# A change to a kernel

A Trainium2 kernel in raw Bass for eight cores. Each change is traced through the code before it is run; then its result is given, and at the end why.

## The inputs

From the reference program:

~~~python
D_MODEL = 1024
BATCH = 1
SEQ = 512
DEPTH = 2
N_HEADS = 16
D_NOPE = 64
D_V = 64
D_CQ = 256
D_CKV = 128
IDX_HEADS = 8
IDX_DIM = 64
TOPK_MAX = 256
Q_BLOCK = 128
W_IN_COLS = D_CQ + D_CKV + IDX_DIM + IDX_HEADS
CONV_WIDTH = 31
D_FF = 4 * D_MODEL
NUM_BUCKETS = 32
MAX_EXACT = 16
MAX_DISTANCE = 128
EPS = 1e-6
N_ATTN_LAYERS = (DEPTH + 1) // 2
N_CONV_LAYERS = DEPTH // 2
kernel_name = "dsa_conformer_interleaved_hybrid"
_drawn_inputs = setup_inputs
def setup_inputs(seed: int = 0) -> dict:
    key = jax.random.key(seed)
    ks = iter(jax.random.split(key, 32))
    nrm = lambda shape, scale: jax.random.normal(next(ks), shape, jnp.float32) * scale
    gain = lambda shape: 1.0 + 0.05 * jax.random.normal(next(ks), shape, jnp.float32)
    nA, nB, D = N_ATTN_LAYERS, N_CONV_LAYERS, D_MODEL
    return {
        "x": nrm((BATCH, SEQ, D), 1.0),
        "norm_mix": gain((DEPTH, D)),
        "norm_mlp": gain((DEPTH, D)),
        "norm_final": gain((D,)),
        "rel_bias": nrm((NUM_BUCKETS, N_HEADS), 0.5),
        "attn_w_in": nrm((nA, D, W_IN_COLS), D ** -0.5),
        "attn_q_norm": gain((nA, D_CQ)),
        "attn_kv_norm": gain((nA, D_CKV)),
        "attn_kidx_norm": gain((nA, IDX_DIM)),
        "attn_w_qidx": nrm((nA, D_CQ, IDX_HEADS * IDX_DIM), D_CQ ** -0.5),
        "attn_w_uq": nrm((nA, D_CQ, N_HEADS * D_NOPE), D_CQ ** -0.5),
        "attn_w_uk": nrm((nA, D_CKV, N_HEADS, D_NOPE), D_CKV ** -0.5),
        "attn_w_uv": nrm((nA, D_CKV, N_HEADS, D_V), D_CKV ** -0.5),
        "attn_w_o": nrm((nA, N_HEADS * D_V, D), (N_HEADS * D_V) ** -0.5),
        "conv_w_pw1": nrm((nB, D, 2 * D), D ** -0.5),
        "conv_b_pw1": nrm((nB, 2 * D), 0.02),
        "conv_w_dw": nrm((nB, CONV_WIDTH, D), CONV_WIDTH ** -0.5),
        "conv_b_dw": nrm((nB, D), 0.02),
        "conv_ln_g": gain((nB, D)),
        "conv_ln_b": nrm((nB, D), 0.02),
        "conv_w_pw2": nrm((nB, D, D), D ** -0.5),
        "conv_b_pw2": nrm((nB, D), 0.02),
        "mlp_w_up": nrm((DEPTH, D, D_FF), D ** -0.5),
        "mlp_w_down": nrm((DEPTH, D_FF, D), D_FF ** -0.5),
    }
def setup_inputs(seed=0):
    import zlib
    import numpy as np
    out = dict(_drawn_inputs(seed))
    spreads = {}
    factors = {'attn_kv_norm': 3.133,
     'conv_b_pw1': 6.557,
     'conv_b_dw': 3.889,
     'conv_ln_b': 7.811,
     'conv_b_pw2': 4.455,
     'conv_ln_g': 3.833}
    for name, (base, spread) in spreads.items():
        noise = np.random.default_rng([zlib.crc32(name.encode()), seed]).standard_normal(out[name].shape)
        drawn = base * np.exp(spread * noise) if base else spread * noise
        out[name] = __import__('jax').numpy.asarray(drawn.astype(out[name].dtype))
    for name, factor in factors.items():
        out[name] = (out[name] * factor).astype(out[name].dtype)
    return out
~~~

## The kernel

This version passes the check below. Parts that the changes do not touch are left out, as marked.

~~~python
from contextlib import ExitStack
import concourse.bass as bass
from concourse import mybir
from concourse.alu_op_type import AluOpType as ALU
F32 = mybir.dt.float32
ACT = mybir.ActivationFunctionType
AXIS = mybir.AxisListType
CORES = 8
P = 128
SEQ, D, D_FF = 512, 1024, 4096
KT = D // P
HEADS, D_HEAD = 16, 64
D_CQ, D_CKV = 256, 128
IDX_HEADS, IDX_DIM = 8, 64
W_IN = D_CQ + D_CKV + IDX_DIM + IDX_HEADS
KW_COLS = IDX_DIM + IDX_HEADS
Q_COLS = KW_COLS + D_CQ
G_QN, G_KIN, G_PLACES = KT, KT + 2, 16
TOPK = min(256, SEQ // 4)
# ... lines 20 to 26 stand in the diff
KB = SEQ // P
# ... lines 28 to 34 stand in the diff
GROUPS = D_FF // FF
C_WO, C_MLP0 = 0, 4
C_PW1 = C_MLP0 + 8 * GROUPS
C_PW2 = C_PW1 + 8
C_MLP1 = C_PW2 + 4
CHUNKS = C_MLP1 + 8 * GROUPS
RING, EARLY = 18, 10
def mlp_chunk(layer, kind, j):
    first = (C_MLP0, C_MLP1)[layer]
    if kind == "up":
        return first + (4 * j if j < 2 else 8 * j - 8)
    return first + min(8 * j + 12, 8 * GROUPS - 4 * (GROUPS - j))
V_MIX0, V_MLP0, V_MIX1, V_MLP1, V_QN, V_BDW, V_LNG, V_LNB, V_DW = 0, 8, 16, 24, 32, 34, 42, 50, 58
# ... lines 48 to 54 stand in the diff
ACT_TAPS = BATCH * ACT_BATCHES
VECTOR_BATCHES = tuple(range(ACT_TAPS, TAPS, BATCH))
V_STEPS = 2 * len(VECTOR_BATCHES) - 1
HALF = KT // 2
PAUSES = {"first inputs": 8, "exponentials": 2,
          "first probabilities": 0, "deviations": 5, "gated rows": 14, "second pointwise sums": 8,
          "attention's sums": 6, "first MLP's sums": 4}
def program(nc, first_in, own_x, causal, vectors, rel_bias, buckets, w_qidx, w_uq, w_uk, w_uv,
            b_pw2, norm_final, weights, out):
    rev_dram = nc.dram_tensor("reversed_bias", (HEADS, REV), F32, kind="Internal")
    ctx = ExitStack()
    with ctx:
# ... lines 67 to 71 left out
        attn_b = sb("attn_b", [P, 4096])
        sa = sb("sa", [P, 4096])
        sc = sb("sc", [P, 5120])
        x = sb("x", [ROWS, D])
        vec = sb("vec", [P, V_ALL])
        ident = sb("ident", [P, P])
        ones = sb("ones", [P, P])
        pick, small = sb("pick", [ROWS, P]), sb("small", [P, 240])
        ps = ctx.enter_context(nc.psum_tensor("ps", [P, 8, 512], F32))
        def tiles(ap, n):
            return ap.rearrange("p (k n) -> p k n", n=n)
        attn_a = ring[:, EARLY:RING, :].rearrange("p c n -> p (c n)")
        band = tiles(attn_a[0:ROWS, 0:HEADS * BAND], BAND)
        ckv = tiles(attn_a[:, 3584:4096], P)
        lg = tiles(attn_a[0:ROWS, 4096:4096 + HEADS * SEQ], SEQ)
        val = tiles(attn_a[:, 12288:16384], HEADS * D_HEAD)
        xin = tiles(attn_a[:, 4096:4096 + KT * (SEQ + W_IN)], SEQ + W_IN)
        xkT, win = xin[:, :, 0:SEQ], xin[:, :, SEQ:SEQ + W_IN]
        gain = attn_a[:, 4096 - G_PLACES:4096]
        wqidx, wuq = tiles(attn_a[:, 12288:13312], 512), tiles(attn_a[:, 13312:15360], 1024)
        def newest_first(ap):
            last = ap[:, ap.shape[1] - 1:ap.shape[1]]
            return bass.AP(tensor=last.tensor, offset=last.offset, ap=[last.ap[0], [-1, ROWS]])
        wuk, wuv = tiles(attn_b[:, 0:1024], P), attn_b[:, 1024:2048]
# ... lines 96 to 108 stand in the diff
        relu_own, relu_halo = tiles(attn_b[:, 0:1024], 512), tiles(attn_b[:, 1024:1536], 256)
        hid_own = [attn_b[:, 1536 + 512 * b:2048 + 512 * b] for b in range(2)]
        hid_halo = [attn_b[:, 2560 + 256 * b:2816 + 256 * b] for b in range(2)]
        xg = tiles(sc[:, 1024:1792], ROWS)
        h3T = tiles(sc[:, 1792:2560], ROWS)
        glu_own, glu_halo = tiles(sc[:, 2560:3072], 256), tiles(sc[:, 3072:3328], P)
        gate = sc[:, 3328:3712].rearrange("p (b m n) -> p b m n", b=2, n=ROWS)
        uT, conv, dev, dsq = tiles(sc[:, 4096:4864], ROWS), sc[:, 0:512], sc[:, 512:1024], sc[:, 1024:1536]
        act_taps, tap_sums, products = ([t[:, 512 * i:512 * i + 512].rearrange("p (m j n) -> p m j n", m=2, n=OWN) for i in r]
                                        for t, r in ((attn_b, range(ACT_PLACES)), (attn_b, range(ACT_PLACES, ACT_PLACES + 2)),
                                                     (sa, range(2))))
        z, sz, squares = sc[:, 2560:3072], sc[:, 3072:3584], sc[:, 2560:3584]
        x3g = tiles(sc[:, 1536:2048], OWN)
# ... lines 122 to 128 stand in the diff
        isum, nmax, sums = (small[0:ROWS, 56 + 16 * i:72 + 16 * i] for i in range(3))
        rsum = tiles(sc[0:ROWS, 704:960], P)
        ms, rr = [small[0:ROWS, 120 + i:121 + i] for i in range(4)], [small[0:ROWS, 124 + i:125 + i] for i in range(4)]
        ms3 = [small[0:OWN, 222 + i:223 + i] for i in range(2)]
        mean, rr2, rr_parts = small[:, 128:192], small[:, 232:234], small[0:ROWS, 234:236]
        inv, root, step = (sc[:, 1536 + OWN * i:1536 + OWN * i + OWN] for i in range(3))
        inv10, root10, step10 = (small[:, 192 + i:193 + i] for i in range(3))
# ... lines 136 to 142 stand in the diff
         halo_mm, chain, glu_mm, glu_own_rdy, glu_halo_rdy, gate_rdy, u_rdy, ut_mm, tap, mean_mm, dev_rdy, dsq_rdy,
         var_mm, z_rdy, silu_rdy, table_rdy, act_taps_rdy, conv_rdy, val_mm, val_rdy, inv_rdy, root_rdy,
         ones_rdy, y_rdy, nfin_in, batch_summed, parts_rdy, pick_rdy, pick_mm, rr2_rdy) = (
# ... lines 146 to 152 stand in the diff
                "rc_rdy", "pt_mm", "pt_rdy", "pv_mm", "o_rdy", "ot_mm", "rt_rdy", "x_rdy", "ss_rdy", "rr_rdy",
                "used", "xt_mm", "xg_rdy", "relu_rdy", "hid_rdy", "ht_mm",
                "halo_mm", "chain", "glu_mm", "glu_own_rdy", "glu_halo_rdy", "gate_rdy", "u_rdy", "ut_mm", "tap", "mean_mm",
                "dev_rdy", "dsq_rdy", "var_mm", "z_rdy", "silu_rdy", "table_rdy", "act_taps_rdy",
                "conv_rdy", "val_mm", "val_rdy", "inv_rdy", "root_rdy", "ones_rdy", "y_rdy", "nfin_in",
                "batch_summed", "parts_rdy", "pick_rdy", "pick_mm", "rr2_rdy"))
        x_in = [sem(f"x_in{i}") for i in range(len(X_PARTS))]
        ring_in = [sem(f"ring_in{i}") for i in range(RING)]
        def col(v, k=0):
            return vec[:, v + k:v + k + 1]
# ... lines 163 to 175 left out
        def slot_free(sp, c):
            if c >= RING:
                sp.wait_ge(used, c - RING + 1)
            elif c >= EARLY + 6:
                sp.wait_ge(pv_mm, HEADS // 2)
            elif c >= EARLY + 2:
                sp.wait_ge(pt_mm, 4 * (c - EARLY - 1))
            elif c >= EARLY:
                sp.wait_ge(kT_mm, 1)
                sp.wait_ge(bias_added, HEADS)
        block = ctx.enter_context(nc.Block())
        @block.sync
        def _(sp):
            for i, (first, end) in enumerate(X_PARTS):
                places = slice(G_PLACES + (SEQ + W_IN) * first if first else 0, G_PLACES + (SEQ + W_IN) * end)
# ... lines 191 to 202 stand in the diff
                slot_free(sp, c)
                sp.dma_start(at(c), weights[c]).then_inc(ring_in[c % RING], 16)
            load(0)
            sp.wait_ge(rev_rdy, 1)
            sp.dma_start(rev_dram.ap(), revs).then_inc(rev_out, 16)
            load(1)
            load(2)
            sp.wait_ge(rev_out, 16)
            skewed = bass.AP(tensor=rev_dram, offset=0, ap=[[1, ROWS], [REV, HEADS], [1, BAND]])
            sp.dma_start(band[:, :, :], skewed).then_inc(band_in, 16)
            for c in range(3, CHUNKS):
                load(c)
                if c == C_MLP0 + 12:
                    sp.wait_ge(x_rdy, 2)
                    sp.dma_start(bp2, b_pw2).then_inc(bias_in, 16)
                    sp.dma_start(nfin, norm_final.to_broadcast([OWN, D])).then_inc(nfin_in, 16)
            sp.wait_ge(y_rdy, 2)
            sp.dma_start(out, y).then_inc(out_done, 16)
            sp.wait_ge(out_done, 16)
        @block.gpsimd
        def _(pool):
            pool.memset(ident[:, :], 0.0).then_inc(const_rdy, 1)
            pool.memset(ones[:, :], 1.0).then_inc(const_rdy, 1)
# ... lines 226 to 232 stand in the diff
                    pool.wait_ge(steps[0], steps[1])
                link(pool.tensor_tensor(y, v, exponent[:, 0:v.shape[1]], ALU.pow))
# ... lines 235 to 258 stand in the diff
                pool.tensor_tensor(lg[:, h, NEAR:SEQ], lg[:, h, NEAR:SEQ], band[:, h, :], ALU.subtract).then_inc(bias_added, 1)
        @block.scalar
        def _(act):
            roots = [0]
            def square_root(dst, src):
                roots[0] += 1
                act.wait_ge(inv_rdy, roots[0])
                act.activation(dst, src, ACT.Sqrt).then_inc(root_rdy, 1)
            def load_table(function):
                tables[0] += 1
                act.activation(small[:, 231:232], ones[:, 0:1], function).then_inc(table_rdy, 1)
                act.wait_ge(table_rdy, tables[0])
            tables = [0]
            act.wait_ge(const_rdy, 2)
            load_table(ACT.Exp)
            for k in range(KT):
# ... lines 275 to 281 stand in the diff
                               scale=gain[:, G_QN + n:G_QN + n + 1]).then_inc(cqT_rdy, 1)
            act.wait_ge(kid_mm, 2)
            for half in range(2):
                act.activation(kidT[IDX_DIM * half:IDX_DIM * half + IDX_DIM, 256:512], ps[0:IDX_DIM, 1, 0:256], ACT.Copy).then_inc(
                    kid_rdy, 1)
            act.activation(wT, newest_first(ps[IDX_DIM:KW_COLS, 1, 0:256]), ACT.Copy).then_inc(wT_rdy, 1)
# ... lines 288 to 335 stand in the diff
            def exponential(t):
                act.wait_ge(nm_rdy, t + 1)
                act.activation(lg[:, t, :], lg[:, t, :], ACT.Exp, scale=-1.0, bias=nmax[:, t:t + 1],
                               accum_out=sums[:, t:t + 1]).then_inc(ex_rdy, 1)
            for h in range(HEADS - 4):
                take_logits(h)
            for i in range(KB):
                act.wait_ge(val_mm, i + 1)
                act.activation(val[:, i, 0:512], ps[:, 2 + i % 2, :], ACT.Copy).then_inc(val_rdy, 1)
            take_logits(HEADS - 4)
            take_logits(HEADS - 3)
            exponential(0)
            take_logits(HEADS - 2)
            exponential(1)
            take_logits(HEADS - 1)
            for t in range(2, HEADS + 2):
# ... lines 352 to 354 left out
                if h >= 0:
# ... lines 356 to 358 left out
                    act.activation(pT[:, h % 4, :], ps[:, h % 2, 0:KB * ROWS], ACT.Copy).then_inc(pt_rdy, 1)
            def norm_stat(n, rows):
                act.wait_ge(x_rdy, 2 * n + 2)
                act.activation(squares[0:rows, :] if n else junk[0:rows, :], x[0:rows, :], ACT.Square, scale=D ** -0.5,
                               accum_out=ms[n][0:rows, :]).then_inc(ss_rdy, 1)
# ... lines 364 to 396 left out
            def scale_rows(g):
# ... lines 398 to 401 left out
                act.activation(glu_own[:, g % 2, :], ps[:, g % 2, 0:256], ACT.Copy, scale=rr2[:, 0:1]).then_inc(glu_own_rdy, 1)
            def gates(g):
# ... lines 404 to 406 left out
                for m in range(2):
                    act.activation(gate[:, g % 2, m, :], values_and_gates(g)[:, m, 1, :], ACT.Sigmoid,
                                   bias=col(V_PW1 + KT, 2 * g + m)).then_inc(gate_rdy, 1)
            def multiply_taps(g, number):
# ... lines 411 to 413 left out
                for m in range(2):
                    for j in range(BATCH):
                        i = BATCH * number + j
                        last = act.activation(act_taps[batch % ACT_PLACES][:, m, j, :], uT[:, 2 * g + m, i:i + OWN], ACT.Identity,
                                              scale=col(V_DW, TAPS * (2 * g + m) + i), bias=0.0 if i else col(V_BDW, 2 * g + m))
# ... lines 419 to 429 left out
            for half in range(2):
                t = slice(HALF * OWN * half, HALF * OWN * (half + 1))
                act.wait_ge(dev_rdy, half + 1)
                act.activation(dsq[:, t], dev[:, t], ACT.Square, scale=D ** -0.5).then_inc(dsq_rdy, 1)
# ... lines 434 to 436 left out
            for k in range(KT):
                t = slice(OWN * k, OWN * k + OWN)
                act.wait_ge(z_rdy, k // HALF + 1)
                act.activation(sz[:, t], z[:, t], ACT.Silu, scale=col(V_LNG, k), bias=col(V_LNB, k)).then_inc(silu_rdy, 1)
# ... lines 441 to 443 left out
            for half in range(2):
                t = slice(512 * half, 512 * half + 512)
                act.wait_ge(x_rdy, 7 + half)
                act.activation(last_squares[:, half, :], x[0:OWN, t], ACT.Square, scale=D ** -0.5,
                               accum_out=ms3[half]).then_inc(ss_rdy, 1)
            square_root(root10[0:OWN, 0:1], inv10[0:OWN, 0:1])
            act.wait_ge(rr_rdy, 5)
            act.activation(y[:, 512:1024], y[:, 512:1024], ACT.Copy, scale=rr[3][0:OWN, :]).then_inc(y_rdy, 1)
        @block.vector
        def _(dve):
            links = [0]
            def link(ins):
                links[0] += 1
                ins.then_inc(chain, 1)
                dve.wait_ge(chain, links[0])
            roots = [0]
            def inverse_root(dst, v, i, y, t):
                roots[0] += 1
                dve.reciprocal(i, v).then_inc(inv_rdy, 1)
                dve.wait_ge(root_rdy, roots[0])
                link(dve.tensor_tensor(t, y, y, ALU.mult))
                link(dve.tensor_tensor(t, t, v, ALU.mult))
                link(dve.tensor_scalar(t, t, -0.5, 1.5, ALU.mult, ALU.add))
                return dve.tensor_tensor(dst, y, t, ALU.mult)
# ... lines 468 to 471 left out
            dve.memset(ss5[:, 4:5], 1.0).then_inc(ones_rdy, 1)
            dve.memset(ms5[:, 4:5], 1.0).then_inc(ones_rdy, 1)
            dve.memset(rr_parts, 0.0).then_inc(parts_rdy, 1)
            dve.wait_ge(const_rdy, 3)
            dve.tensor_copy(tiles(pick[0:OWN, :], OWN), ident[0:OWN, 0:OWN].unsqueeze(1).to_broadcast([OWN, 2, OWN])).then_inc(
                pick_rdy, 1)
            dve.tensor_copy(tiles(pick[OWN:ROWS, :], HALO),
                            ident[OWN:ROWS, OWN:ROWS].unsqueeze(1).to_broadcast([HALO, 4, HALO])).then_inc(pick_rdy, 1)
            def scale_weights(k, part, done):
                dve.tensor_scalar(win[:, k, part], win[:, k, part], gain[:, k:k + 1], None, ALU.mult).then_inc(done, 1)
            def add_squares(k):
                dve.wait_ge(sqk_rdy, k + 1)
                if k >= 2:
                    dve.wait_ge(ssum_add, k - 1)
                dve.tensor_tensor(ssum, ssum if k >= 2 else sqk[:, 0, :], sqk[:, k % 2, :], ALU.add).then_inc(ssum_add, 1)
            for k in range(KT):
                dve.wait_ge(x_in[X_PART[k]], 16)
                scale_weights(k, slice(0, Q_COLS), win_rdy)
                if k < KT - 1:
                    scale_weights(k, slice(Q_COLS, W_IN), ckvw_rdy)
                if k >= 2:
                    add_squares(k - 1)
            add_squares(KT - 1)
            dve.wait_ge(kid_mm, 1)
# ... lines 496 to 523 stand in the diff
                dve.match_replace(score, m8, score, TAKEN).then_inc(taken, 1)
                dve.wait_ge(taken, 2 * r + 2)
            dve.tensor_scalar(score, score, TAKEN, -MASKED, ALU.not_equal, ALU.mult).then_inc(mask_rdy, 1)
            dve.wait_ge(mask_rdy, 1)
            dve.tensor_tensor(score, score, caus, ALU.subtract).then_inc(mask_rdy, 1)
            dve.wait_ge(mask_rdy, 2)
            for t in range(HEADS + 6):
                if t < HEADS:
                    dve.wait_ge(bias_added, t + 1)
                    dve.tensor_tensor_reduce(lg[:, t, :], lg[:, t, :], score, 1.0, 3e38, ALU.add, ALU.min,
                                             nmax[:, t:t + 1]).then_inc(nm_rdy, 1)
                if t in ODD_VALUES:
                    i = KB + ODD_VALUES.index(t)
                    dve.wait_ge(val_mm, i + 1)
                    dve.tensor_copy(val[:, i - KB, 512:1024], ps[:, 6 + i % 2, :]).then_inc(val_rdy, 1)
                if t % 2 == 1 and 3 <= t < HEADS + 3:
# ... lines 540 to 546 left out
                    dve.tensor_copy(tiles(rsum[:, pair % 2, :], D_HEAD), isum[:, two].unsqueeze(2).to_broadcast([ROWS, 2, D_HEAD])).then_inc(
                        rc_rdy, 1)
                if t % 2 == 1 and t >= 7:
# ... lines 550 to 554 left out
                    dve.tensor_tensor(oT[:, pair, :], ps[:, 2 + pair % 2, 0:ROWS], rows_rsum[:, pair % 2, :], ALU.mult).then_inc(
# ... lines 556 to 561 left out
            for half in range(2):
                t = slice(512 * half, 512 * half + 512)
                dve.tensor_tensor(x[0:OWN, t], own_half(half), x[0:OWN, t], ALU.add).then_inc(x_rdy, 1)
            def scaled_tiles(n, dst, rows, gain):
                for half in range(2):
                    dve.wait_ge(xt_mm, 2 * n + half + 1)
                    four = slice(4 * half, 4 * half + 4)
                    dve.tensor_tensor(dst[:, four, :], tiles(ps[:, 2 + half, 0:4 * rows], rows),
                                      vec[:, gain + 4 * half:gain + 4 * half + 4].unsqueeze(2).to_broadcast([P, 4, rows]),
                                      ALU.mult).then_inc(xg_rdy, 1)
# ... lines 572 to 582 left out
            for half in range(2):
                t = slice(512 * half, 512 * half + 512)
                dve.scalar_tensor_tensor(x[0:OWN, t], own_half(half), rr[0][0:OWN, :], x[0:OWN, t], ALU.mult,
                                         ALU.add).then_inc(x_rdy, 1)
# ... lines 587 to 595 left out
            def scale_halo(g):
# ... lines 597 to 599 left out
                dve.tensor_scalar(glu_halo[:, g % 2, :], ps[:, 2 + g % 2, 0:P], rr2[:, 1:2], None, ALU.mult).then_inc(
                    glu_halo_rdy, 1)
            def gate_values(g):
                dve.wait_ge(gate_rdy, 2 * g + 2)
                for m in range(2):
                    dve.scalar_tensor_tensor(uT[:, 2 * g + m, :], values_and_gates(g)[:, m, 0, :], col(V_PW1, 2 * g + m),
                                             gate[:, g % 2, m, :], ALU.add, ALU.mult).then_inc(u_rdy, 1)
                dve.wait_ge(u_rdy, U_STEPS * g + 2)
                rows = uT[:, 2 * g:2 * g + 2, OWN:ROWS]
                dve.tensor_scalar(rows, rows, col(V_HALO), None, ALU.mult).then_inc(u_rdy, 1)
# ... lines 610 to 615 left out
            def multiply(g, number):
                dst = products[number % 2] if number else tap_sums[g % 2]
                i = VECTOR_BATCHES[number]
                dve.tensor_tensor(dst[:, :, 0:min(BATCH, TAPS - i), :], *windows(g, i), ALU.mult).then_inc(tap, 1)
            def add(g, number, after):
                n, total = min(BATCH, TAPS - VECTOR_BATCHES[number]), tap_sums[g % 2]
                dve.wait_ge(tap, V_STEPS * g + after)
                dve.tensor_tensor(total[:, :, 0:n, :], total[:, :, 0:n, :], products[number % 2][:, :, 0:n, :],
                                         ALU.add).then_inc(tap, 1)
            def take_sums(g):
                dve.wait_ge(batch_summed, (ACT_BATCHES + 1) * (g + 1))
                dve.tensor_reduce(tiles(conv, OWN)[:, 2 * g:2 * g + 2, :], unit_sums(g).rearrange("p m j n -> p m n j"), AXIS.X,
                                  ALU.add).then_inc(conv_rdy, 1)
# ... lines 629 to 657 left out
            for half in range(2):
                t = slice(HALF * OWN * half, HALF * OWN * (half + 1))
                dve.tensor_tensor(tiles(dev[:, t], OWN), tiles(conv[:, t], OWN), over(mean, HALF), ALU.subtract).then_inc(
# ... lines 661 to 665 left out
            for half in range(2):
                t = slice(HALF * OWN * half, HALF * OWN * (half + 1))
                zt = tiles(z[:, t], OWN)
                dve.tensor_tensor(zt, tiles(dev[:, t], OWN), over(rstd, HALF), ALU.mult).then_inc(z_rdy, 1)
            dve.wait_ge(used, C_MLP1)
            for half in range(2):
                t = slice(512 * half, 512 * half + 512)
                dve.tensor_tensor(x[0:OWN, t], own_half(half), x[0:OWN, t], ALU.add).then_inc(x_rdy, 1)
# ... lines 674 to 679 left out
            for half in range(2):
                t = slice(512 * half, 512 * half + 512)
                dve.scalar_tensor_tensor(x[0:OWN, t], own_half(half), rr[2][0:OWN, :], x[0:OWN, t], ALU.mult,
                                         ALU.add).then_inc(x_rdy, 1)
            dve.wait_ge(nfin_in, 16)
            for half in range(2):
                t = slice(512 * half, 512 * half + 512)
                dve.wait_ge(x_rdy, 7 + half)
                last = dve.tensor_tensor(y[:, t], x[0:OWN, t], nfin[:, t], ALU.mult)
            link(last)
            dve.wait_ge(ss_rdy, 5)
            link(dve.tensor_tensor(ms3[0], ms3[0], ms3[1], ALU.add))
            row_inverse_root(rr[3][0:OWN, :], ms3[0], OWN).then_inc(rr_rdy, 1)
            dve.wait_ge(rr_rdy, 5)
            dve.tensor_scalar(y[:, 0:512], y[:, 0:512], rr[3][0:OWN, :], None, ALU.mult).then_inc(y_rdy, 1)
        @block.tensor
        def _(pe):
            def keep_clock(pause, bank):
                for _ in range(PAUSES[pause]):
                    pe.matmul(ps[:, bank, 0:P], ones[:, :], ones[:, :], start=True, stop=True)
# ... lines 700 to 706 stand in the diff
                for n in range(2):
                    last = pe.matmul(ps[:, 2 + n, 0:ROWS], win[:, k, KW_COLS + P * n:KW_COLS + P * n + P],
                                     xkT[:, k, SEQ - ROWS:SEQ], start=k == 0, stop=k == KT - 1)
                if k == KT - 1:
                    last.then_inc(cq_mm, 1)
                for half in range(2):
                    last = pe.matmul(ps[0:KW_COLS, half, 0:256], win[:, k, 0:KW_COLS], xkT[:, k, 256 * half:256 * half + 256],
# ... lines 714 to 778 stand in the diff
                        half = slice(64 * e, 64 * e + 64)
                        last = pe.matmul(ps[:, LATENT_BANKS[2 * e + n], ROWS * t:ROWS * t + ROWS], wuk[half, 4 * n + t, :],
                                         qhT[half, 4 * n + t, :], start=True, stop=True)
# ... lines 782 to 790 stand in the diff
                    kb, part = VALUE_ORDER[i]
                    if i % KB >= 2:
                        pe.wait_ge(val_rdy, i - 1)
                    pe.matmul(ps[:, (6 if part else 2) + i % 2, :], ckvT[:, P * kb:P * kb + P], wuv[:, 512 * part:512 * part + 512], start=True,
# ... lines 795 to 801 stand in the diff
                if h >= 2:
                    pe.wait_ge(lg_rdy, h - 1)
                pe.matmul(ps[0:ROWS, 6 + h % 2, :], qlT[:, h, :], ckvT, start=True, stop=True).then_inc(lg_mm, 1)
            def values(pair):
                pe.wait_ge(pt_rdy, 2 * pair + 2)
                if pair >= 2:
                    pe.wait_ge(o_rdy, pair - 1)
                for k in range(KB):
                    for e in range(2):
                        h = 2 * pair + e
                        last = pe.matmul(ps[D_HEAD * e:D_HEAD * e + D_HEAD, 2 + pair % 2, 0:ROWS],
                                         val[:, k, D_HEAD * h:D_HEAD * h + D_HEAD], pT[:, h % 4, ROWS * k:ROWS * k + ROWS],
                                         start=k == 0, stop=k == KB - 1)
                last.then_inc(pv_mm, 1)
            def inverse_sums(pair):
# ... lines 817 to 819 left out
                pe.transpose(ps[:, 4 + pair % 2, 0:ROWS], rsum[:, pair % 2, :], ident[0:ROWS, 0:ROWS]).then_inc(ot_mm, 1)
# ... lines 821 to 831 left out
            def out_rows(pair, rows):
                w, first, last = tiles(at(C_WO + pair // 2), D)[:, pair % 2, :], pair == 0, pair == KT - 1
# ... lines 834 to 851 left out
            for p in range(KT + 2):
                if p == 1:
                    keep_clock("first probabilities", 5)
                for t in range(2 * p, min(2 * p + 2, HEADS)):
# ... lines 856 to 862 left out
                    if t in (1, 2, 3, 4):
                        pe.wait_ge(lg_rdy, HEADS)
                        key_values(KB + t - 1, KB + t)
                if p == 1:
                    pe.wait_ge(val_rdy, KB)
                if p == 3:
                    pe.wait_ge(val_rdy, 2 * KB)
# ... lines 870 to 882 left out
            def product(first_chunk, own, halo, own_bank, halo_bank, first, last, halo_first=False, second_half=0):
                def own_rows():
                    for part in range(4):
                        w = tiles(at(first_chunk + part), D)
                        if halo is None or not halo_first:
                            chunk_wait(pe, first_chunk + part)
# ... lines 889 to 895 left out
                def halo_rows():
                    for part in range(4):
                        w = tiles(at(first_chunk + part), D)
                        if halo_first:
                            chunk_wait(pe, first_chunk + part)
# ... lines 901 to 915 left out
            def mlp(layer):
# ... lines 917 to 937 left out
                def own_side(j, f):
                    first = P * (f % 4) + OWN * (f // 4)
                    return hid_own[j % 2][:, first:first + OWN]
                def halo_side(j, f):
                    first = P * (f % 2) + HALO * (f // 2)
# ... lines 943 to 992 left out
            def by_channel(g):
# ... lines 994 to 997 left out
                dst = values_and_gates(g)
# ... lines 999 to 1003 left out
            def sum_taps(g, numbers):
                for number in numbers:
# ... lines 1006 to 1013 left out
                    pe.matmul(unit_sums(g), ident[:, :], batch, start=number == 0, stop=number == ACT_BATCHES).then_inc(
# ... lines 1015 to 1043 left out
            for part in range(4):
                pe.wait_ge(silu_rdy, 2 * part + 2)
                chunk_wait(pe, C_PW2 + part)
# ... lines 1047 to 1053 left out
def kernel(**inputs):
# ... lines 1055 to 1104 left out
    for core in range(CORES):
# ... lines 1106 to 1112 left out
        first = _np.concatenate([by_partition(keys.T), first_weights], axis=2).reshape(P, -1)
# ... lines 1114 to 1124 left out
~~~

## The check

Each version is built for the chip and then run in the instruction-level simulator with its race detector on. The run must end, and the outputs must be finite and agree with the reference within bounds. A version can fail by a data race, a semaphore race, a deadlock, NaN or inf, wrong values, a read of memory that it has not written, or a refusal by the build. The simulator fills memory that was never written with NaN and refuses most reads of bytes that still belong to an earlier tile.

## Change 1, to the kernel above

~~~diff
--- before.py
+++ after.py
@@ -20,7 +20,7 @@
 NB, MAX_DISTANCE = 32, 128
 TAPS = 31
 EPS = 1e-6
-MASKED, NOT_YET, TAKEN = -1e30, -3e38, -3.4e38
+MASKED, NOT_YET, TAKEN = -1e30, -1e30, -3.4e38
 OWN = SEQ // CORES
 HALO = 32
 ROWS = OWN + HALO
@@ -28,7 +28,7 @@
 NEAR = SEQ - ROWS - MAX_DISTANCE
 BAND = SEQ - NEAR
 REV = ROWS - 1 + BAND
-X_PARTS = ((0, 1), (1, 2), (2, 4), (4, 6), (6, 7), (7, 8))
+X_PARTS = tuple((k, k + 1) for k in range(KT))
 X_PART = tuple(i for i, (first, end) in enumerate(X_PARTS) for _ in range(first, end))
 CHUNK = 2048
 FF = 1024
@@ -48,7 +48,8 @@
 V_KVN = V_DW + KT * TAPS
 V_KIN, V_PW1 = V_KVN + 1, V_KVN + 2
 V_HALO, V_ALL = V_PW1 + 2 * KT, V_PW1 + 2 * KT + 1
-SCORE_BANKS, LATENT_BANKS = (6, 7, 0, 1), (1, 0, 4, 3)
+SCORE_BANKS, LATENT_BANKS = (0, 1, 2), (0, 1, 2, 3)
+EARLY_KEYS = 3
 VALUE_ORDER = tuple((kb, part) for part in range(2) for kb in range(KB))
 ODD_VALUES = (4, 5, 6, 7)
 UNITS, BATCH, ACT_BATCHES, ACT_PLACES = 4, 4, 3, 6
@@ -96,13 +97,13 @@
         qlT, ckvT = tiles(attn_b[:, 2048:3584], ROWS), attn_b[:, 3584:4096]
         qiT, qhT, cqT = tiles(sa[:, 0:384], ROWS), tiles(sa[:, 384:1152], ROWS), tiles(sa[:, 1152:1344], ROWS)
         wT, ksq, kidT = sa[IDX_DIM:KW_COLS, 1344:1344 + ROWS], sa[0:IDX_DIM, 1600:2112], sa[:, 2112:2624]
-        cqsq, rdiag, kvsq = sc[:, 1728:1920], tiles(attn_b[:, 2048:2560], P), tiles(attn_b[:, 2560:3072], P)
+        cqsq, factors, kvsq = sc[:, 1728:1920], tiles(attn_b[:, 2048:2432], ROWS), tiles(attn_b[:, 2560:3072], P)
         relu_s = tiles(sa[0:ROWS, 2624:3648], SEQ)
         score = sc[0:ROWS, 0:512]
         pT, oT = tiles(sc[:, 1536:3072], KB * ROWS), tiles(sc[:, 3840:4608], ROWS)
         caus = sc[0:ROWS, 4608:5120]
         rows_rsum = tiles(sc[:, 512:704], ROWS)
-        sqk, ssum = tiles(sc[:, 0:1024], SEQ), sc[:, 1024:1536]
+        sqk, ssum, both = tiles(sc[:, 0:1024], SEQ), sc[:, 1024:1536], sc[:, 512:1024]
         junk = sc[:, 2304:3328]
         relb, onehot, revs = sc[0:NB, 3328:3344], sc[0:NB, 3344:3344 + REV], sc[0:HEADS, 3840:3840 + REV]
         bp2, nfin = sa[0:1, 2048:3072], sa[0:OWN, 3072:4096]
@@ -122,7 +123,7 @@
         last_squares = tiles(sc[0:OWN, 0:1024], 512)
         y = sc[0:OWN, 3584:4608]
         ss5, ms5, v5, r5, y5, t5 = (small[:, 5 * i:5 * i + 5] for i in range(6))
-        ksum, v4, r4, y4, t4 = (small[:, 128 + 4 * i:132 + 4 * i] for i in range(5))
+        v4, y4, t4 = (small[:, 128 + 4 * i:132 + 4 * i] for i in range(3))
         exponent, v10 = small[:, 32:37], small[:, 148:149]
         wsc = small[0:ROWS, 40:48]
         m8 = small[0:ROWS, 48:56]
@@ -136,7 +137,7 @@
         variance, rstd = sc[:, 1728:1792], sc[:, 4608:4672]
         (vec_in, xo_in, rel_in, caus_in, wq_in, wuq_in, wu_in, rev_out, band_in, bias_in, out_done, const_rdy,
          win_rdy, ckvw_rdy, sqk_rdy, ssum_add, rev_mm, rev_rdy, cq_mm, kid_mm, kid_rdy, wT_rdy, wsc_mm, wsc_rdy, ksq_rdy, ksum_mm,
-         ksum_rdy, step4, r4_rdy, rdiag_rdy, scale_mm, scaled, cqsq_rdy, cqsum_mm, ckv_mm, stat_rdy, step5, r5_rdy, ckv_rdy,
+         ksum_rdy, step4, both_rdy, factors_rdy, scale_mm, scaled, cqsq_rdy, cqsum_mm, ckv_mm, stat_rdy, step5, r5_rdy, ckv_rdy,
          kT_mm, kT_rdy, cqT_rdy, qi_mm, qi0_rdy, qi_rdy, qh_mm, qh_rdy, sc_mm, sc_relu, sc_acc, taken,
          mask_rdy, ql_mm, ql_rdy, lg_mm, lg_rdy, bias_added, is_rdy, nm_rdy, ex_rdy, rc_rdy, pt_mm, pt_rdy, pv_mm,
          o_rdy, ot_mm, rt_rdy, x_rdy, ss_rdy, rr_rdy, used, xt_mm, xg_rdy, relu_rdy, hid_rdy, ht_mm,
@@ -146,7 +147,7 @@
             sem(name) for name in (
                 "vec_in", "xo_in", "rel_in", "caus_in", "wq_in", "wuq_in", "wu_in", "rev_out", "band_in", "bias_in",
                 "out_done", "const_rdy", "win_rdy", "ckvw_rdy", "sqk_rdy", "ssum_add", "rev_mm", "rev_rdy", "cq_mm", "kid_mm",
-                "kid_rdy", "wT_rdy", "wsc_mm", "wsc_rdy", "ksq_rdy", "ksum_mm", "ksum_rdy", "step4", "r4_rdy", "rdiag_rdy",
+                "kid_rdy", "wT_rdy", "wsc_mm", "wsc_rdy", "ksq_rdy", "ksum_mm", "ksum_rdy", "step4", "both_rdy", "factors_rdy",
                 "scale_mm", "scaled", "cqsq_rdy", "cqsum_mm", "ckv_mm", "stat_rdy", "step5", "r5_rdy", "ckv_rdy",
                 "kT_mm", "kT_rdy", "cqT_rdy", "qi_mm", "qi0_rdy", "qi_rdy", "qh_mm", "qh_rdy", "sc_mm", "sc_relu", "sc_acc", "taken",
                 "mask_rdy", "ql_mm", "ql_rdy", "lg_mm", "lg_rdy", "bias_added", "is_rdy", "nm_rdy", "ex_rdy",
@@ -191,12 +192,12 @@
                 sp.dma_start(attn_a[:, 4096 - G_PLACES + places.start:4096 - G_PLACES + places.stop],
                              first_in[:, places]).then_inc(x_in[i], 16)
             sp.dma_start(wqidx[:, :, :], w_qidx).then_inc(wq_in, 16)
-            sp.dma_start(wuq[:, :, :], w_uq).then_inc(wuq_in, 16)
+            sp.dma_start(caus, causal).then_inc(caus_in, 16)
             sp.dma_start(relb, rel_bias).then_inc(rel_in, 16)
             sp.dma_start(onehot, buckets).then_inc(rel_in, 16)
+            sp.dma_start(x[:, :], own_x).then_inc(xo_in, 16)
+            sp.dma_start(wuq[:, :, :], w_uq).then_inc(wuq_in, 16)
             sp.dma_start(vec[:, :], vectors).then_inc(vec_in, 16)
-            sp.dma_start(caus, causal).then_inc(caus_in, 16)
-            sp.dma_start(x[:, :], own_x).then_inc(xo_in, 16)
             sp.dma_start(wuk[:, :, :], w_uk).then_inc(wu_in, 16)
             sp.dma_start(wuv, w_uv).then_inc(wu_in, 16)
             def load(c):
@@ -226,7 +227,7 @@
             pool.wait_ge(const_rdy, 2)
             pool.affine_select(out=ident[:, :], in_=ident[:, :], compare_op=ALU.not_equal, fill=1.0, base=0,
                                pattern=[[-1, P]], channel_multiplier=1).then_inc(const_rdy, 1)
-            def inverse_root(dst, v, y, t, steps):
+            def inverse_root(v, y, t, steps):
                 def link(ins):
                     steps[1] += 1
                     ins.then_inc(steps[0], 1)
@@ -235,24 +236,20 @@
                 link(pool.tensor_tensor(t, y, y, ALU.mult))
                 link(pool.tensor_tensor(t, t, v, ALU.mult))
                 link(pool.tensor_scalar(t, t, -0.5, 1.5, ALU.mult, ALU.add))
-                return pool.tensor_tensor(dst, y, t, ALU.mult)
             pool.memset(exponent, -0.5).then_inc(step5, 1)
             pool.wait_ge(step5, 1)
-            pool.wait_ge(ksum_rdy, 2)
-            pool.tensor_scalar(v4, ss5[:, 0:4], EPS, EPS * EPS, ALU.mult, ALU.add).then_inc(step4, 1)
-            pool.wait_ge(step4, 1)
-            pool.tensor_tensor(v4, v4, ksum, ALU.add).then_inc(step4, 1)
-            pool.wait_ge(step4, 2)
-            inverse_root(r4, v4, y4, t4, [step4, 2]).then_inc(r4_rdy, 1)
-            pool.wait_ge(r4_rdy, 1)
-            for b in range(KB):
-                pool.tensor_scalar(rdiag[:, b, :], ident[:, :], r4[:, b:b + 1], None, ALU.mult).then_inc(rdiag_rdy, 1)
-            pool.wait_ge(stat_rdy, KB + 2)
-            pool.tensor_scalar(v5, ss5, EPS, EPS * EPS, ALU.mult, ALU.add).then_inc(step5, 1)
+            pool.wait_ge(ksum_rdy, 1)
+            inverse_root(v4, y4, t4, [step4, 0])
+            pool.tensor_tensor(factors, y4.unsqueeze(2).to_broadcast([P, KB, ROWS]), t4.unsqueeze(2).to_broadcast([P, KB, ROWS]),
+                               ALU.mult).then_inc(factors_rdy, 1)
+            pool.wait_ge(stat_rdy, 2)
+            pool.tensor_scalar(v5, ss5, EPS * EPS, None, ALU.add).then_inc(step5, 1)
+            pool.wait_ge(stat_rdy, KB + 3)
             pool.wait_ge(step5, 2)
             pool.tensor_tensor(v5, v5, ms5, ALU.add).then_inc(step5, 1)
             pool.wait_ge(step5, 3)
-            inverse_root(r5, v5, y5, t5, [step5, 3]).then_inc(r5_rdy, 1)
+            inverse_root(v5, y5, t5, [step5, 3])
+            pool.tensor_tensor(r5, y5, t5, ALU.mult).then_inc(r5_rdy, 1)
             pool.wait_ge(band_in, 16)
             for h in range(HEADS):
                 pool.wait_ge(lg_rdy, h + 1)
@@ -275,7 +272,7 @@
                 act.wait_ge(x_in[X_PART[k]], 16)
                 if k >= 2:
                     act.wait_ge(ssum_add, max(k - 2, 1))
-                act.activation(sqk[:, k % 2, :], xkT[:, k, :], ACT.Square, scale=D ** -0.5).then_inc(sqk_rdy, 1)
+                act.activation(sqk[:, k % 2, :], xkT[:, k, :], ACT.Square, scale=(EPS / D) ** 0.5).then_inc(sqk_rdy, 1)
             act.wait_ge(cq_mm, 1)
             for n in range(2):
                 act.activation(cqT[:, n, :], newest_first(ps[:, 2 + n, 0:ROWS]), ACT.Copy,
@@ -288,48 +285,49 @@
             act.wait_ge(kid_rdy, 4)
             act.activation(ksq, kidT[0:IDX_DIM, :], ACT.Square, scale=IDX_DIM ** -0.5).then_inc(ksq_rdy, 1)
             act.wait_ge(qi_mm, 2)
-            act.activation(qiT[:, 2:4, :].rearrange("p k n -> p (k n)"), ps[:, 4, 0:2 * ROWS], ACT.Copy,
+            act.activation(qiT[:, 2:4, :].rearrange("p k n -> p (k n)"), ps[:, 3, P:P + 2 * ROWS], ACT.Copy,
                            scale=gain[:, G_KIN:G_KIN + 1]).then_inc(qi_rdy, 1)
+            for n in range(2):
+                act.activation(cqsq[:, ROWS * n:ROWS * n + ROWS], newest_first(ps[:, 2 + n, 0:ROWS]), ACT.Square,
+                               scale=D_CQ ** -0.5).then_inc(cqsq_rdy, 1)
             for h in range(IDX_HEADS):
                 act.wait_ge(sc_mm, h + 1)
                 if h >= 2:
                     act.wait_ge(sc_acc, h - 1)
-                act.activation(relu_s[:, h % 2, :], ps[0:ROWS, SCORE_BANKS[h % 4], :], ACT.Relu).then_inc(sc_relu, 1)
+                act.activation(relu_s[:, h % 2, :], ps[0:ROWS, SCORE_BANKS[h % 3], :], ACT.Relu).then_inc(sc_relu, 1)
                 if h == 3:
                     act.wait_ge(ksum_mm, 1)
-                    act.activation(ss5[:, 0:4], ps[:, 2, 208:212], ACT.Copy).then_inc(ksum_rdy, 1)
-                    act.activation(ksum, ps[:, 2, 212:216], ACT.Copy).then_inc(ksum_rdy, 1)
+                    act.activation(v4, ps[:, 3, 408:412], ACT.Copy).then_inc(ksum_rdy, 1)
             act.wait_ge(rev_mm, 1)
-            act.activation(revs, ps[0:HEADS, 7, 0:REV], ACT.Copy).then_inc(rev_rdy, 1)
-            for n in range(2):
-                act.activation(cqsq[:, ROWS * n:ROWS * n + ROWS], newest_first(ps[:, 2 + n, 0:ROWS]), ACT.Square,
-                               scale=D_CQ ** -0.5).then_inc(cqsq_rdy, 1)
+            act.activation(revs, ps[0:HEADS, 0, 0:REV], ACT.Copy).then_inc(rev_rdy, 1)
+            act.wait_ge(cqsum_mm, 1)
             act.wait_ge(ones_rdy, 2)
+            act.activation(ss5[:, 0:4], ps[:, 3, 412:416], ACT.Copy).then_inc(stat_rdy, 1)
             act.wait_ge(xo_in, 16)
-            act.activation(junk[0:ROWS, :], x[:, :], ACT.Square, scale=D ** -0.5, accum_out=ss5[0:ROWS, 4:5]).then_inc(stat_rdy, 1)
-            act.wait_ge(cqsum_mm, 1)
-            act.activation(ms5[0:ROWS, 4:5], ps[0:ROWS, 2, 216:217], ACT.Copy).then_inc(stat_rdy, 1)
-            act.wait_ge(ckv_mm, 1)
+            act.activation(junk[0:ROWS, :], x[:, :], ACT.Square, scale=(EPS / D) ** 0.5,
+                           accum_out=ss5[0:ROWS, 4:5]).then_inc(stat_rdy, 1)
+            act.activation(ms5[0:ROWS, 4:5], ps[0:ROWS, 3, 416:417], ACT.Copy).then_inc(stat_rdy, 1)
             for b in range(KB):
-                act.activation(kvsq[:, b, :], ps[:, 5, P * b:P * b + P], ACT.Square, scale=D_CKV ** -0.5,
+                act.wait_ge(ckv_mm, b + 1)
+                act.activation(kvsq[:, b, :], ps[:, 4 + b, 0:P], ACT.Square, scale=D_CKV ** -0.5,
                                accum_out=ms5[:, b:b + 1]).then_inc(stat_rdy, 1)
             def queries(n):
                 act.wait_ge(qh_mm, n + 1)
-                act.activation(qhT[:, 4 * n:4 * n + 4, :].rearrange("p k n -> p (k n)"), ps[:, 4 - n, 0:4 * ROWS], ACT.Copy,
+                act.activation(qhT[:, 4 * n:4 * n + 4, :].rearrange("p k n -> p (k n)"), ps[:, 1 + 2 * n, 0:4 * ROWS], ACT.Copy,
                                scale=-D_HEAD ** -0.5).then_inc(qh_rdy, 1)
             queries(0)
             queries(1)
             latents = qlT.rearrange("p (g m e) n -> p g e m n", m=4, e=2)
             act.wait_ge(r5_rdy, 1)
             for b in range(KB):
-                act.activation(ckv[:, b, :], ps[:, 5, P * b:P * b + P], ACT.Copy, scale=r5[:, b:b + 1]).then_inc(ckv_rdy, 1)
+                act.activation(ckv[:, b, :], ps[:, 4 + b, 0:P], ACT.Copy, scale=r5[:, b:b + 1]).then_inc(ckv_rdy, 1)
             for i, n in enumerate((0, 2, 1, 3)):
                 act.wait_ge(ql_mm, i + 1)
                 act.activation(latents[:, n % 2, n // 2], tiles(ps[:, LATENT_BANKS[n], 0:4 * ROWS], ROWS),
                                ACT.Copy).then_inc(ql_rdy, 1)
             act.wait_ge(kT_mm, 1)
             act.wait_ge(vec_in, 16)
-            act.activation(ckvT, ps[:, 7, :], ACT.Copy, scale=col(V_KVN)).then_inc(kT_rdy, 1)
+            act.activation(ckvT, ps[:, 4, :], ACT.Copy, scale=col(V_KVN)).then_inc(kT_rdy, 1)
             def take_logits(h):
                 act.wait_ge(lg_mm, h + 1)
                 act.activation(lg[:, h, :], ps[0:ROWS, 6 + h % 2, :], ACT.Copy, scale=r5[0:ROWS, 4:5]).then_inc(lg_rdy, 1)
@@ -496,28 +494,29 @@
             for half in range(2):
                 dve.tensor_copy(kidT[IDX_DIM * half:IDX_DIM * half + IDX_DIM, 0:256], ps[0:IDX_DIM, 0, 0:256]).then_inc(kid_rdy, 1)
             dve.wait_ge(qi_mm, 1)
-            dve.tensor_scalar(qiT[:, 0:2, :].rearrange("p k n -> p (k n)"), ps[:, 5, 0:2 * ROWS], gain[:, G_KIN:G_KIN + 1], None,
+            dve.tensor_scalar(qiT[:, 0:2, :].rearrange("p k n -> p (k n)"), ps[:, 2, P:P + 2 * ROWS], gain[:, G_KIN:G_KIN + 1], None,
                               ALU.mult).then_inc(qi0_rdy, 1)
+            dve.wait_ge(ssum_add, KT - 1)
+            dve.tensor_scalar(both[IDX_DIM:P, :], ssum[IDX_DIM:P, :], EPS * EPS / (P - IDX_DIM), None, ALU.add).then_inc(both_rdy, 1)
+            dve.wait_ge(ksq_rdy, 1)
+            dve.tensor_tensor(both[0:IDX_DIM, :], ssum[0:IDX_DIM, :], ksq, ALU.add).then_inc(both_rdy, 1)
             scale_weights(KT - 1, slice(Q_COLS, W_IN), ckvw_rdy)
             dve.wait_ge(wsc_mm, 1)
-            dve.tensor_scalar(wsc, ps[0:ROWS, 2, 200:208], (IDX_HEADS * IDX_DIM) ** -0.5, None, ALU.mult).then_inc(wsc_rdy, 1)
+            dve.tensor_scalar(wsc, ps[0:ROWS, 3, 400:408], (IDX_HEADS * IDX_DIM) ** -0.5, None, ALU.mult).then_inc(wsc_rdy, 1)
             dve.wait_ge(wsc_rdy, 1)
-            dve.wait_ge(ssum_add, KT - 1)
+            dve.wait_ge(caus_in, 16)
             for h in range(IDX_HEADS):
                 dve.wait_ge(sc_relu, h + 1)
                 if h == 0:
-                    ins = dve.tensor_scalar(score, relu_s[:, 0, :], wsc[:, 0:1], None, ALU.mult)
+                    ins = dve.scalar_tensor_tensor(score, relu_s[:, 0, :], wsc[:, 0:1], caus, ALU.mult, ALU.add)
                 else:
                     dve.wait_ge(sc_acc, h)
                     ins = dve.scalar_tensor_tensor(score, relu_s[:, h % 2, :], wsc[:, h:h + 1], score, ALU.mult, ALU.add)
                 ins.then_inc(sc_acc, 1)
             dve.wait_ge(scale_mm, 1)
             dve.wait_ge(sc_acc, IDX_HEADS)
-            dve.tensor_tensor(score, score, ps[0:ROWS, 6, :], ALU.mult).then_inc(scaled, 1)
-            dve.wait_ge(caus_in, 16)
+            dve.tensor_tensor(score, score, ps[0:ROWS, 2, :], ALU.mult).then_inc(scaled, 1)
             dve.wait_ge(scaled, 1)
-            dve.tensor_tensor(score, score, caus, ALU.add).then_inc(scaled, 1)
-            dve.wait_ge(scaled, 2)
             for r in range(TOPK // 8):
                 dve.max(m8, score).then_inc(taken, 1)
                 dve.wait_ge(taken, 2 * r + 1)
@@ -700,7 +699,7 @@
             pe.wait_ge(const_rdy, 3)
             keep_clock("first inputs", 6)
             def latent_keys(b, k):
-                return pe.matmul(ps[:, 5, P * b:P * b + P], xkT[:, k, P * b:P * b + P], win[:, k, Q_COLS:W_IN], start=k == 0,
+                return pe.matmul(ps[:, 4 + b, 0:P], xkT[:, k, P * b:P * b + P], win[:, k, Q_COLS:W_IN], start=k == 0,
                                  stop=k == KT - 1)
             for k in range(KT):
                 pe.wait_ge(win_rdy, k + 1)
@@ -714,65 +713,73 @@
                                      start=k == 0, stop=k == KT - 1)
                     if k == KT - 1:
                         last.then_inc(kid_mm, 1)
-            def feature_tiles(bank, w, first, n):
+                if k < EARLY_KEYS:
+                    pe.wait_ge(ckvw_rdy, k + 1)
+                    for b in range(KB):
+                        latent_keys(b, k)
+            def feature_tiles(bank, w, first, n, place=0):
                 for t in range(n):
                     f = slice(P * (first + t), P * (first + t) + P)
                     for k in range(2):
-                        last = pe.matmul(ps[:, bank, ROWS * t:ROWS * t + ROWS], w[:, k, f], cqT[:, k, :], start=k == 0,
+                        last = pe.matmul(ps[:, bank, place + ROWS * t:place + ROWS * t + ROWS], w[:, k, f], cqT[:, k, :], start=k == 0,
                                          stop=k == 1)
                 return last
             pe.wait_ge(wq_in, 16)
             pe.wait_ge(cqT_rdy, 2)
-            feature_tiles(5, wqidx, 0, 2).then_inc(qi_mm, 1)
-            feature_tiles(4, wqidx, 2, 2).then_inc(qi_mm, 1)
+            feature_tiles(2, wqidx, 0, 2, P).then_inc(qi_mm, 1)
+            feature_tiles(3, wqidx, 2, 2, P).then_inc(qi_mm, 1)
             pe.wait_ge(kid_rdy, 4)
             for h in range(IDX_HEADS):
                 half = slice(IDX_DIM * (h % 2), IDX_DIM * (h % 2) + IDX_DIM)
                 if h == 0:
                     pe.wait_ge(qi0_rdy, 1)
+                if h == 1:
+                    pe.wait_ge(wT_rdy, 1)
                 if h == 2:
-                    pe.wait_ge(wT_rdy, 1)
-                    pe.transpose(ps[0:ROWS, 2, 200:208], wT, ident[IDX_DIM:KW_COLS, IDX_DIM:KW_COLS]).then_inc(wsc_mm, 1)
-                if h == 4:
                     pe.wait_ge(qi_rdy, 1)
-                if h >= 4:
-                    pe.wait_ge(sc_relu, h - 3)
-                pe.matmul(ps[0:ROWS, SCORE_BANKS[h % 4], :], qiT[half, h // 2, :], kidT[half, :], start=True, stop=True).then_inc(
+                    pe.wait_ge(cqsq_rdy, 2)
+                    pe.transpose(ps[0:ROWS, 3, 400:408], wT, ident[IDX_DIM:KW_COLS, IDX_DIM:KW_COLS]).then_inc(wsc_mm, 1)
+                if h >= 3:
+                    pe.wait_ge(sc_relu, h - 2)
+                pe.matmul(ps[0:ROWS, SCORE_BANKS[h % 3], :], qiT[half, h // 2, :], kidT[half, :], start=True, stop=True).then_inc(
                     sc_mm, 1)
                 if h == 3:
-                    pe.wait_ge(ksq_rdy, 1)
-                    pe.wait_ge(ssum_add, KT - 1)
+                    pe.wait_ge(both_rdy, 2)
                     pe.wait_ge(wsc_rdy, 1)
                     for b in range(KB):
-                        pe.matmul(ps[:, 2, 208 + b:209 + b], ssum[:, P * b:P * b + P], ones[:, 0:1], start=True, stop=True)
-                        last = pe.matmul(ps[:, 2, 212 + b:213 + b], ksq[:, P * b:P * b + P], ones[0:IDX_DIM, 0:1], start=True,
-                                         stop=True)
+                        last = pe.matmul(ps[:, 3, 408 + b:409 + b], both[:, P * b:P * b + P], ones[:, 0:1], start=True, stop=True)
                     last.then_inc(ksum_mm, 1)
+            def rest_of_latent_keys(b):
+                for k in range(EARLY_KEYS, KT):
+                    last = latent_keys(b, k)
+                last.then_inc(ckv_mm, 1)
             pe.wait_ge(ckvw_rdy, KT)
+            rest_of_latent_keys(0)
+            pe.wait_ge(factors_rdy, 1)
+            pe.wait_ge(sc_relu, 6)
             for b in range(KB):
-                for k in range(KT):
-                    last = latent_keys(b, k)
-                if b == 0:
-                    pe.wait_ge(rel_in, 32)
-                    pe.wait_ge(sc_relu, 6)
-                    pe.matmul(ps[0:HEADS, 7, 0:REV], relb, onehot, start=True, stop=True).then_inc(rev_mm, 1)
-                if b == 1:
-                    pe.wait_ge(sc_relu, 5)
-                    for part in range(KB):
-                        pe.wait_ge(rdiag_rdy, part + 1)
-                        r = pe.matmul(ps[0:ROWS, 6, P * part:P * part + P], ones[:, 0:ROWS], rdiag[:, part, :], start=True, stop=True)
-                    r.then_inc(scale_mm, 1)
-            last.then_inc(ckv_mm, 1)
-            pe.wait_ge(cqsq_rdy, 2)
+                last = pe.transpose(ps[0:ROWS, 2, P * b:P * b + P], factors[:, b, :], ident[:, :])
+            last.then_inc(scale_mm, 1)
+            pe.wait_ge(rel_in, 32)
+            pe.wait_ge(sc_relu, 7)
+            pe.matmul(ps[0:HEADS, 0, 0:REV], relb, onehot, start=True, stop=True).then_inc(rev_mm, 1)
+            pe.wait_ge(ksum_rdy, 1)
+            for b in range(KB):
+                pe.matmul(ps[:, 3, 412 + b:413 + b], ssum[:, P * b:P * b + P], ones[:, 0:1], start=True, stop=True)
             for n in range(2):
-                last = pe.matmul(ps[0:ROWS, 2, 216:217], cqsq[:, ROWS * n:ROWS * n + ROWS], ones[:, 0:1], start=n == 0, stop=n == 1)
+                last = pe.matmul(ps[0:ROWS, 3, 416:417], cqsq[:, ROWS * n:ROWS * n + ROWS], ones[:, 0:1], start=n == 0, stop=n == 1)
             last.then_inc(cqsum_mm, 1)
+            for b in range(1, KB):
+                rest_of_latent_keys(b)
             pe.wait_ge(wuq_in, 16)
-            feature_tiles(4, wuq, 0, 4).then_inc(qh_mm, 1)
             pe.wait_ge(sc_relu, IDX_HEADS)
+            feature_tiles(1, wuq, 0, 4).then_inc(qh_mm, 1)
+            pe.wait_ge(stat_rdy, 3)
             feature_tiles(3, wuq, 4, 4).then_inc(qh_mm, 1)
             pe.wait_ge(wu_in, 32)
             pe.wait_ge(qh_rdy, 2)
+            pe.wait_ge(rev_rdy, 1)
+            pe.wait_ge(scaled, 1)
             for n in range(2):
                 for t in range(4):
                     for e in range(2):
@@ -782,9 +789,8 @@
                         if t == 3:
                             last.then_inc(ql_mm, 1)
             pe.wait_ge(ckv_rdy, KB)
-            pe.wait_ge(rev_rdy, 1)
             for b in range(KB):
-                last = pe.transpose(ps[:, 7, P * b:P * b + P], ckv[:, b, :], ident[:, :])
+                last = pe.transpose(ps[:, 4, P * b:P * b + P], ckv[:, b, :], ident[:, :])
             last.then_inc(kT_mm, 1)
             def key_values(first, end):
                 for i in range(first, end):
@@ -795,7 +801,6 @@
                               stop=True).then_inc(val_mm, 1)
             pe.wait_ge(kT_rdy, 1)
             pe.wait_ge(ql_rdy, 4)
-            pe.wait_ge(scaled, 1)
             for h in range(HEADS):
                 if h == HEADS - 4:
                     key_values(0, KB)
~~~

### Trace

1. The hunks in order.
 - NOT_YET goes from -3e38 to -1e30, equal to MASKED.
 - X_PARTS becomes eight single parts, so `x_in` has eight semaphores.
 - SCORE_BANKS becomes (0,1,2), LATENT_BANKS (0,1,2,3), EARLY_KEYS 3.
 - `rdiag` becomes `factors` (attn_b 2048:2432); `both` is sc[512:1024]; `ksum` and `r4` go, and v4, y4, t4 sit at small 128:140.
 - Semaphores r4_rdy and rdiag_rdy become both_rdy and factors_rdy.
 - SP loads are reordered.
 - Pool: `inverse_root` loses its last product; `factors` is written by broadcast.
 - ScalarE: EPS is folded into squares, cqsq moves earlier, banks move.
 - VectorE: `both` is added, and caus enters at h == 0.
 - TensorE: latent keys go to banks 4..7, the first three k early; small sums move to bank 3.

2. Bank 2 and 3 during the input loop. cq sums hold columns 0:192 (ROWS = 96) of banks 2 and 3; kid sums hold banks 0 and 1. Latent keys use 4..7, columns 0:128. Each bank has one open group, so `start=k == 0` clears no foreign partial sum. The warm-up matmuls use bank 6, before k=0 on the same queue. For columns, cq n uses only 0:96 of bank 2+n, and qi uses 128:320. The qi `start` comes after cq stops, and only bits are cleared.

3. PSUM collision: qi0 writes bank 2 after `pe.wait_ge(cqT_rdy, 2)`, so the ScalarE reads of 2 and 3 are done. The later cqsq reads of banks 2 and 3 come after ScalarE waits `qi_mm, 2`. But VectorE reads bank 2 columns 128:320 after `qi_mm, 1`, while ScalarE reads bank 2 columns 0:96 for cqsq n=0. Does anything order these two? VectorE waits `qi_mm >= 1` and copies; ScalarE waits `kid_rdy 4`, does ksq, waits `qi_mm 2`, writes qiT[2:4] from bank 3, then reads bank 2. No ScalarE wait on qi0_rdy precedes it in the printed lines. Both are reads of bank 2, all partitions. The Trainium skill's PSUM page says two engines on one bank and quadrant at once collide, reads against reads included. Whether this simulator's race detector flags two reads is the point left open; a data race usually needs a write.

4. The same test against the old version: qi0 in bank 5 was read by VectorE, qi 2:4 in bank 4 by ScalarE, and cqsq read bank 2 after `rev_mm`. wsc in bank 2 was read by VectorE before sc_acc, which was ordered. Old value evacuation: VectorE bank 6+i%2, i=4..7, against `lg_rdy HEADS`, also ordered. The old kernel therefore shows no read pair that shares a bank.

5. Other bank 3 accesses. The wsc transpose into bank 3 columns 400:408 waits qi_rdy and cqsq_rdy 2, so ScalarE's reads of banks 2 and 3 are over. VectorE reads 400:408 after wsc_mm; the next bank 3 write waits `wsc_rdy, 1`. h=2 scores write bank 2: ScalarE cqsq is over, and VectorE's qi0 read is covered by qi0_rdy at h=0. ScalarE reads v4 from bank 3 after ksum_mm; sums 412:417 wait `ksum_rdy, 1`; queries(1) bank 3 waits `stat_rdy, 3`. stat_rdy order: 412:416, junk, 416, so 3 covers both reads.

6. Scores: banks h%3, with `sc_relu >= h-2` from h=3. Bank 0 and 1 at h=0,1 overwrite kid: `kid_rdy 4` covers both kid halves, and wT reads bank 1, closed by `wT_rdy` at h == 1. Transposed factors into bank 2: the last use is h=5, and `sc_relu, 6` covers it. rev in bank 0: h=6, `sc_relu, 7`. uq in bank 1: h=7, `sc_relu, IDX_HEADS`. Latents: bank 0 waits rev_rdy, bank 2 waits scaled, banks 1 and 3 wait qh_rdy 2.

7. Deadlock at h=3: PE waits both_rdy 2, which needs ksq_rdy and ssum_add 7. VectorE does both before wsc, and ksq precedes qi on ScalarE. ScalarE at h=3 waits ksum_mm after its relu; its relu of h=2 needs sc_acc 1, which needs wsc_rdy and caus_in. PE posts wsc_mm at h=2, before waiting on wsc_rdy. PE continues to h=4: sc_relu 2; h=5 needs sc_relu 3. No cycle. Early latent keys wait ckvw_rdy k+1 ≤ 3, which VectorE posts in its loop.

8. `both` occupies sc[512:1024], the second place of sqk. The last reader of sqk[:,1] is add_squares(7), increment 7 of ssum_add; VectorE waits 7 first. Rows 64:128 and 0:64 are disjoint. score is sc[0:512], sqk place 0, whose last reader also lies within that wait. rsum and rows_rsum come much later. The operands of `both` start at partition 0 (sa 0:64, ssum 0:64) and 64 for the other: same quadrant.

9. Values. ssum is EPS·mean-square; ksq's sum is mean square of kid; the constant adds 64·EPS²/64 = EPS². v4 = EPS·ms + EPS² + ksum, the old expression. v5 = ss5 + EPS² + ms5, also equal; ss5 column 4 for rows 96:128 is 1.0, benign. Pool adds after stat_rdy 2 (ss5 copy and junk accumulation) and KB+3 = 7. stat count: 2 + 1 + 4 = 7.

10. Factors: y4 is pow(v,-0.5), t4 the correction; the link waits through the fourth step. The broadcast [128,4,96] product transposes to [96,128] blocks, each row holding r per key, as ones·rdiag gave. attn_b 2048:2432 clears of qlT, written after ql_mm on PE, after scale_mm's transposes. Does step4 starting at 0 mismatch? pow gives 1, through 4; no other step4 increments remain.

11. Mask timing: caus is now added before the positive scale. If caus is NOT_YET = -1e30 for masked keys, the product must remain below real scores and above TAKEN -3.4e38. r4 is at most 1/sqrt(EPS²) = 1e6 and usually far less, since v is near unit scale; about -1e30 to -1e32 at extremes. The real score is about 1e-30 of it, lost in masked cells only. Finally `score` becomes 0 where TAKEN and 1e30 otherwise, then minus caus: a taken masked key gives 1e30, an untaken one 2e30, both finite; exp's argument is -(min-shift). With early rows having fewer than 128 real keys, masked keys get taken, yet caus again excludes them, provided the host uses NOT_YET or MASKED. Old: 0+3e38; new leaves 1e30, large enough.

12. caus reads `sc[4608:5120]` after caus_in, and relb/onehot/revs end below it. junk is sc 2304:3328, cqsq 1728:1920: no overlap. xo_in, wuq_in keep their own semaphores. lg (attn_a 4096..) overlaps xin: logits follow kT_mm, after all latent keys. Logits in banks 6, 7 need ckv reads done: ckv_rdy KB precedes kT_mm. kT in bank 4 waits ckv_rdy KB. The first values use banks 2, 3 after ql_rdy 4; later users of banks 4 and 5 come after kT_rdy.

13. Back to step 3: how likely do the two reads overlap, and does it count? VectorE's qi0 starts after qi_mm 1; ScalarE first runs the 192-column qi copy after qi_mm 2, so VectorE normally finishes first. But order is not enforced: VectorE has add_squares and kid copies ahead, all before kid_rdy 4, which ScalarE passed. A detector tracking accesses to bytes sees disjoint columns and two reads; one tracking banks sees an unordered pair. The check names PSUM bank conflicts only through the race class.

14. Forecast: dependencies, counts and values close. The riskiest new access is cqsq's bank 2 read beside VectorE's qi0 read; only timing separates them, and no write is involved. A pass is the more likely outcome, with a bank conflict as the main alternative.

Verdict before the run: it passes the check (chance of passing: 66 in 100).

### Result

The version failed with a data race.

~~~text
PsumBankConflict: PSUM bank conflict (core 0): Activation READ(ps) and the earlier DVE READ(ps) both use PSUM bank 2, partitions 0-31, and nothing orders them: the earlier instruction is DVE instruction #30 and engine Activation is only synchronized with DVE instructions through #29.
Prior Instruction I-800 : DVE TensorScalarPtr wait:S[qi_mm]>=1 out=[dt.float32@sa_set:[[4096, 128], [1, 192]]] in=[dt.float32@ps_set+1152:[[4096, 128], [1, 192]], dt.float32@ring_set+24570:[[36864, 128], [1, 1]]] op0=AluOpType.mult reverse0=False op1=AluOpType.bypass reverse1=False apply_transpose=False is_tensor_scalar_addr=False is_scalar_tensor_tensor=False is_tensor_tensor_scan=False negate_second_output=False  update:S[qi0_rdy]++1
Current Instruction I-337 : ACT Activation out=[dt.float32@sc_set+1728:[[5120, 128], [1, 96]]] in=[dt.float32@ps_set+1119:[[4096, 128], [-1, 96]], 0, 0.0625, 0] func=ActivationFunctionType.Square  update:S[cqsq_rdy]++1
~~~

## Trying a fix

Step 3 found this: DVE instruction #30, the `qi0_rdy` copy of bank 2, is unordered against the Activation's `cqsq` square, since Activation is synchronized only through DVE #29. ScalarE needs a wait on `qi0_rdy` after its `qi_rdy` copy, before both squares.

~~~diff
--- before.py
+++ after.py
@@ -288,4 +288,5 @@
             act.activation(qiT[:, 2:4, :].rearrange("p k n -> p (k n)"), ps[:, 3, P:P + 2 * ROWS], ACT.Copy,
                            scale=gain[:, G_KIN:G_KIN + 1]).then_inc(qi_rdy, 1)
+            act.wait_ge(qi0_rdy, 1)
             for n in range(2):
                 act.activation(cqsq[:, ROWS * n:ROWS * n + ROWS], newest_first(ps[:, 2 + n, 0:ROWS]), ACT.Square,
~~~

The wait for the only `qi0_rdy` increment orders DVE's bank 2 read before both squares. VectorE reaches that copy after `kid_mm` and `qi_mm`, before its wait on `ksq_rdy`, and ScalarE has already posted `ksq`, so no cycle arises. No count or space changes. The remaining bank hand-overs appear closed by semaphores; the risk is a second fault in left-out lines, or in values, that the stopped run never reached. Chance of passing: 88 in 100.

The patched version passed the check.

The run confirms that the wait on `qi0_rdy` removes the bank conflict and that no other fault stops the check; the patched version was not run on a chip. The patch cures the fault. It gives up only the freedom of ScalarE's two squares to start before VectorE's qi0 read has completed. The change stays whole, and no other printed place shows the same slip.

## Why change 1 failed

The rule comes from the Trainium skill's PSUM page: two engines that access one bank and quadrant at once collide, read against read included, even at disjoint columns. A wait on TensorE's `qi_mm` says nothing about VectorE's later read.

Before the change, VectorE read qi0 from bank 5, away from the bank 2 read of `cqsq`. The `cqsq` squares also came after the score loop, whose `sc_acc` waits put them behind VectorE's qi0 read. The change moved qi0 into bank 2 and the squares ahead of that loop, and the fault needs both moves.

On a chip, overlap in time would raise PSUM_COLLISION and mostly return wrong data; the wait removes that.

The trace in hindsight. Step 3 found the exact pair and correctly saw that no printed ScalarE wait covers `qi0_rdy`. It then assumed "a data race usually needs a write", although the PSUM page it cited says reads against reads collide. Step 13 fell back on timing ("VectorE normally finishes first"), which orders nothing, and step 14 discounted the pair because "no write is involved". Step 14's "dependencies, counts and values close" is false for the dependencies, since this pair is left open. Applying the cited rule would have decided for a failure by a data race.

Step 13 is right that `kid_rdy` 4 covers VectorE's `kid` copies and not the qi0 read. The message says the same: Activation is synchronized through DVE #29, the last `kid` copy, and the qi0 read is #30.

Step 4 was right about the old places and their order, but its conclusion that no read pair shares a bank is false: VectorE's `wsc` read and ScalarE's `cqsq` read shared bank 2. They were ordered, because `cqsq` was read after the score loop, where ScalarE's `sc_acc` waits put it behind the `wsc` read.

Two slips did not affect the verdict. Step 2 first gives the cq sums columns 0:192 of banks 2 and 3, while each bank holds only 0:96, as the step itself says later. Step 11 bounds the factor by 1e6 but then puts the scaled mask at -1e32 at the extremes; that bound gives -1e36, which is still above TAKEN.

To carry over. When a change packs tiles for two engines into one PSUM bank or moves a read earlier, require for every pair of engines on a bank and quadrant a semaphore wait, direct or through other engines, that covers the earlier access; two reads at disjoint columns count, and likely timing does not.
